# A change to a kernel

A Trainium2 kernel in raw Bass. Each change is traced through the code before it is run; then its result is given, and at the end why.

## The inputs

From the reference program:

~~~python
D_MODEL = 1024
BATCH = 1
SEQ = 128
DEPTH = 2
DEC_BATCH = 1
DEC_SEQ = 128
PAST_LEN = 128
GRID_W = 64
N_EVEN = (DEPTH + 1) // 2
N_ODD = DEPTH // 2
N_DIR = 2
HY_W = D_MODEL // 2
HY_ORDER = 2
HY_BANDS = 16
HY_EMB = 1 + 2 * HY_BANDS
HY_FF = 64
ML_W = D_MODEL // 2
ML_HEADS = 4
ML_HD = ML_W // ML_HEADS
ML_CHUNK = 64
EVEN_IN = 3 * HY_W + 4 * ML_W + N_DIR * 2 * ML_HEADS
ATT_HEADS = 16
ATT_HD = D_MODEL // ATT_HEADS
ATT_KV = 4
ATT_G = ATT_HEADS // ATT_KV
WINDOW = 128
QBLOCK = 128
ROPE_BASE = 10000.0
ODD_IN = (ATT_HEADS + 2 * ATT_KV) * ATT_HD
D_FF = 2816
N_EXPERTS = 8
TOP_K = 2
EPS = 1e-6
NEG = -1e30
kernel_name = "hyena_mlstm_swa_moe_diffusion_step"
~~~

The reference program's inputs, by name, type and shape:

~~~text
x_prompt: float32 [1, 128, 1024]
x_sample: float32 [1, 128, 1024]
state_C: float32 [1, 1, 2, 4, 128, 128]
state_n: float32 [1, 1, 2, 4, 128]
state_m: float32 [1, 1, 2, 4]
cache_k: float32 [1, 1, 4, 128, 64]
cache_v: float32 [1, 1, 4, 128, 64]
c: float32 [1, 1024]
c_ctx: float32 [1024]
norm1_g: float32 [2, 1024]
norm2_g: float32 [2, 1024]
w_ada: float32 [2, 1024, 6144]
b_ada: float32 [2, 6144]
ev_w_in: float32 [1, 1024, 3600]
ev_conv: float32 [1, 3, 1536]
hy_w1: float32 [1, 33, 64]
hy_b1: float32 [1, 64]
hy_w2: float32 [1, 64, 64]
hy_b2: float32 [1, 64]
hy_w3: float32 [1, 64, 2048]
hy_freq: float32 [1, 2, 64]
hy_d: float32 [1, 2, 512]
ml_b_gate: float32 [1, 2, 2, 4]
ml_norm_g: float32 [1, 4, 128]
ev_w_out: float32 [1, 1024, 1024]
ff_w1: float32 [1, 1024, 2816]
ff_w3: float32 [1, 1024, 2816]
ff_w2: float32 [1, 2816, 1024]
at_w_qkv: float32 [1, 1024, 1536]
at_q_g: float32 [1, 64]
at_k_g: float32 [1, 64]
at_sink: float32 [1, 16]
at_w_out: float32 [1, 1024, 1024]
moe_w_router: float32 [1, 1024, 8]
moe_b_router: float32 [1, 8]
moe_w1: float32 [1, 8, 1024, 2816]
moe_w3: float32 [1, 8, 1024, 2816]
moe_w2: float32 [1, 8, 2816, 1024]
~~~

## The kernel

This version passes the check below. Parts that the changes do not touch are left out, as marked.

~~~python
from contextlib import ExitStack, nullcontext
import concourse.bass as bass
import numpy as np
from concourse import mybir
ALU = mybir.AluOpType
ACT = mybir.ActivationFunctionType
F32 = mybir.dt.float32
F32R = mybir.dt.float32r
I32 = mybir.dt.int32
AX = mybir.AxisListType.X
P = 128
D = 1024
KD = D // P
G = 2
T = 128
HW = 512
NH = 4
HD = 128
NDIR = 2
FF = 2816
NE = 8
QH, KV, AHD = 16, 4, 64
ROWS = 40
TW = 256
RAW = 4
RAWX = 6
SPL = 3
NCH = FF // TW
NFW = 3 * NCH
HALFK = KD // 2
XB = 4
EPS = 1e-6
NEG = -1e30
TWO_PI = 2.0 * np.pi
RND = float(1.5 * 2 ** 23)
CONST_COLS = {}
def _columns():
    at = 0
    for name, n in (("ident", P), ("prefix", P), ("mask", 2 * P), ("iota", 2 * P), ("shift", 2 * P),
                    ("fc", P), ("fsn", P), ("fs0", P), ("fd", P), ("gc", P), ("gs0", P), ("gd", P),
                    ("ic", P), ("is", P), ("decay", HW), ("zt", P), ("cos", 32), ("sin", 32), ("tri", 64),
                    ("eps", 1), ("one", 1), ("pair", G), ("spread", 2 * G * ROWS)):
        CONST_COLS[name] = (at, n)
        at += n
    return at
NCONST = _columns()
def constants():
    c = np.zeros((P, NCONST), np.float64)
    def put(name, a):
        at, n = CONST_COLS[name]
        c[:a.shape[0], at:at + n] = a.reshape(a.shape[0], n)
    i = np.arange(P)
    put("ident", np.eye(P))
    put("prefix", (i[:, None] <= i[None, :]).astype(float))
    put("mask", np.stack([np.where(i[:, None] <= i[None, :], 0, NEG),
                          np.where(i[:, None] >= i[None, :], 0, NEG)], 1))
    put("iota", np.broadcast_to(np.arange(2 * P)[None], (P, 2 * P)).copy())
    put("shift", np.stack([(i[:, None] == i[None, :] - 1), (i[:, None] == i[None, :] + 1)], 1).astype(float))
    n2 = 2 * T
    ang = 2 * np.pi * ((i[:, None] * i[None, :]) % n2) / n2
    alt = (-1.0) ** i
    cosm, sinm = np.cos(ang), -np.sin(ang)
    sin_ny, cos_ny = sinm.copy(), cosm.copy()
    sin_ny[:, 0] = alt
    cos_ny[:, 0] = alt
# ... lines 66 to 91 left out
    j = np.arange(NE)
    put("tri", np.broadcast_to((j[None, :] < j[:, None]).astype(float)[None], (P, NE, NE)).copy())
    put("eps", np.full((P, 1), EPS))
    put("one", np.ones((P, 1)))
# ... lines 96 to 104 left out
def trunk(nc, a, o):
    with ExitStack() as ctx:
        ctx.enter_context(nc.allow_non_contiguous_dma(reason="vectors of at most 4 KB into columns"))
        def sb(name, shape, dt=F32):
            return ctx.enter_context(nc.sbuf_tensor(name, shape, dt))
        def sem(name):
            return ctx.enter_context(nc.semaphore(name))
        bank = [ctx.enter_context(nc.psum_tensor(f"bank{i}", [P, 512], F32)) for i in range(8)]
        raw = sb("raw", [P, RAW, 2048])
        cst = sb("cst", [P, NCONST])
        x = sb("x", [P, G, D])
        x_hi = sb("x_hi", [P, KD, G * T], F32R)
        x_lo = sb("x_lo", [P, KD, G * T], F32R)
        w_hi = sb("w_hi", [P, SPL, 2048], F32R)
        w_lo = sb("w_lo", [P, SPL, 2048], F32R)
        xn = sb("xn", [P, G, D])
        Gb = sb("Gb", [P, G, D])
        stage = sb("stage", [2 * G, 2, 512])
        condT = sb("condT", [P, KD, G])
        cond_hl = sb("cond_hl", [P, KD, 2 * G], F32R)
        cond_h0 = sb("cond_h0", [P, KD, 2 * G], F32R)
        warmed = sb("warmed", [P, 8])
        adac = sb("adac", [P, P])
        modc = sb("modc", [P, 2, 6, KD, G])
        sca = sb("sca", [P, 4, KD, G])
        ones = sb("ones", [P, P])
        ssq = sb("ssq", [P, 8])
        rt = sb("rt", [P, 8])
        rstd = sb("rstd", [P, 8])
        gb = sb("gb", [ROWS, 2])
        m0 = sb("m0", [ROWS, 1])
        cols = sb("cols", [P, 4, 64])
        sml = sb("sml", [P, 256])
        hyp = sb("hyp", [64, 64 + 8])
        hyw1 = sb("hyw1", [33, 64])
        nst = sb("nst", [P, 16])
        msm = sb("msm", [P, 96])
        mlx = sb("mlx", [ROWS, 2])
        flag = sb("flag", [1, 1], I32)
        with nc.sbuf_tensor("arena", [P, 16896], F32) as arena:
            pass
        sb("arena_0", [P, 5120])
        PselT = [sb(f"selT{i}", [P, G * T], F32R) for i in range(2)]
        sb("arena_1", [P, 6144 - 5120 - 2 * G * T])
        y_hi = sb("y_hi", [P, D], F32R)
        y_lo = sb("y_lo", [P, D], F32R)
        sb("arena_2", [P, 12800 - 6144 - 2 * D])
        g_hi = sb("g_hi", [P, 2, TW], F32R)
        g_lo = sb("g_lo", [P, 2, TW], F32R)
        sb("arena_high", [P, 16896 - 12800 - 4 * TW])
        hF = Gb[:, :, :].rearrange("p g n -> p (g n)").rearrange("p (k n) -> p k n", k=KD)
        def C(name, rows=P):
            at, n = CONST_COLS[name]
            return cst[0:rows, at:at + n]
        ident = C("ident")
        modb = adac[:, 0:96].rearrange("p (l j) -> p l j", l=2)
        ngc = adac[:, 96:P].rearrange("p (n k) -> p n k", n=4)
        def ar(at, n):
            return arena[:, at:at + n]
        u = ar(0, 3072).rearrange("p (g n) -> p g n", g=G)
        convw = ar(3072, 4608).rearrange("p (w n) -> p w n", w=3)
        spec = ar(7680, 3072).rearrange("p (o i n) -> p o i n", o=2, i=3)
        vrow = ar(10752, 1024).rearrange("p (g n) -> p g n", g=G)
        sigo = ar(11776, 1024).rearrange("p (g n) -> p g n", g=G)
        qT = ar(12800, 1024).rearrange("p (h n) -> p h n", h=NH)
        kT = ar(13824, 1024).rearrange("p (h n) -> p h n", h=NH)
        hy1 = ar(14848, 2048).rearrange("p (i n) -> p i n", i=4)
        hyT = [Gb[:, :, :].rearrange("p g (i n) -> p (g i) n", i=2), hy1]
        taps = ar(10752, 2048).rearrange("p (i n) -> p i n", i=4)
        mags = ar(12800, 2048).rearrange("p (i n) -> p i n", i=4)
        hyhw3 = arena[0:64, 14848:16896]
        skip = Gb[0:1, 0, 0:1024]
        ada_rows = ar(7680, P)
        gcol = arena[0:16, 0:G * T]
        sinb = ar(0, 1024).rearrange("p (i n) -> p i n", i=8)
        rowq = hy1[0:ROWS, :, :].rearrange("p i n -> p (i n)").rearrange("p (i n) -> p i n", i=16)
        WT = ar(3072, 2048).rearrange("p (c n) -> p c n", c=16)
        ST = ar(5120, 2048).rearrange("p (c n) -> p c n", c=16)
# ... lines 183 to 192 left out
        ckd = ar(8704, 512).rearrange("p (v d n) -> p v d n", v=KV, d=2)
        ckT = [ar(c, 512).rearrange("p (v n) -> p v n", v=KV) for c in (9216, 5120)]
        kd = ar(3072, 1024).rearrange("p (g v d n) -> p g v d n", g=G, v=KV, d=2)
        cv = ar(9728, 256)
        Pb = [ar(9984, 1536), ar(11520, 1536)]
        PTb = [ar(13056, 1536), ar(14592, 1536)]
        qkg = ar(16128, 128)
        sinkb = ar(16256, 16)
        Psel = [ar(4096 + 256 * i, 256).rearrange("p (g n) -> p g n", g=G) for i in range(2)]
        acc = ar(8192, 2048).rearrange("p (g n) -> p g n", g=G)
        sa = [ar(10240 + 256 * i, 256) for i in range(2)]
        grow = [ar(10752 + 256 * i, 256) for i in range(2)]
        tmpf = ar(11264, 1024).rearrange("p (i n) -> p i n", i=2)
        rw = ar(12288, 512)
        tmpr = ar(14848, 1024).rearrange("p (i n) -> p i n", i=2)
        slot = [sem(f"slot{i}_filled") for i in range(RAWX)]
        ld_c = sem("ld_cond")
        ld_k = sem("ld_constants")
        ld_x = sem("ld_x")
        ld_a = sem("ld_adaln")
        ac_mm = sem("adaln_constants_turned")
        ac_t = sem("adaln_constants_taken")
        ld_h = sem("ld_hyena")
        ld_h2 = sem("ld_hyena_skip")
        ld_g = sem("ld_gate_rows")
        ld_cw = sem("ld_conv")
        ld_n = sem("ld_states")
        ld_C = [sem("ld_state_C_forward"), sem("ld_state_C_backward")]
        ld_mg = sem("ld_mlstm_gain")
        ld_at = sem("ld_attention")
        ld_r = sem("ld_router")
        pz = sem("pool_zeroed")
        dve = sem("dve_chain")
        act = sem("act_chain")
        stored = sem("outputs_stored")
        stored_st = sem("states_stored")
        stored_kv = sem("keys_values_stored")
        cond_ok = sem("cond_silu")
        ada_stg = sem("ada_rows_staged")
        ada_col = sem("ada_columns_made")
# ... lines 233 to 247 left out
        hT_d = sem("modulated_by_dve")
        cond_s = sem("cond_split")
        tj_t = sem("projection_taken")
        g_rows = sem("gate_rows_ready")
# ... lines 252 to 325 left out
        def columns(w, c0, n):
            return [w[:, c0:c0 + n].rearrange("(k p) n -> p k n", p=P)]
        def halves(w, c0, n=512):
            t = columns(w, c0, n)[0]
            return [t[:, 0:HALFK, :], t[:, HALFK:KD, :]]
        base_q, base_v, base_o, base_g = 3 * HW, 3 * HW + 2 * HW, 3 * HW + 3 * HW, 3 * HW + 4 * HW
        NB = 6 * D // 512
# ... lines 333 to 345 left out
        WOUT = len(stream)
# ... lines 347 to 349 left out
        QKV_BLOCKS = (2, 0, 1)
# ... lines 351 to 354 left out
        AOUT = QKV0 + 6
        MOE0 = QKV0 + len(late)
        GATHERS = NE + 1
        assert XB * NFW % RAWX == 0 and NE * NFW % RAWX == 0 and XB * NFW % SPL == 0 and NE % XB == 0
        def split_tile(n, k):
            return [t[:, n % SPL, :].rearrange("p (k n) -> p k n", k=k) for t in (w_hi, w_lo)]
        def raw_slot(n, p=None):
            if n < MOE0:
                s, fills = n % RAW, n // RAW + 1
            else:
                s = (n - MOE0) % RAWX
                fills = (n - MOE0) // RAWX + 1
                if s < RAW:
                    s = (MOE0 + s) % RAW
                    fills += len(range(s, MOE0, RAW))
            place = raw[:, s, :] if s < RAW else ar(2048 * (s - RAW), 2048)
            return place, slot[s], plus(p, XB * NFW // RAWX * 32, 32 * fills)
        def tile_columns(n):
            return 16 * KD if n == IN0 else 2048
        def high_of(eng, n, p=None):
            place, filled, count = raw_slot(n, p)
            eng.wait_ge(filled, count)
            if n >= SPL:
                eng.wait_ge(used, plus(p, XB * NFW, n - SPL + 1))
            c = slice(0, tile_columns(n))
            nc.scalar.copy(w_hi[:, n % SPL, c], place[:, c]).then_inc(hi_ok, 1)
        def low_of(eng, n, p=None):
            eng.wait_ge(hi_ok, plus(p, XB * NFW, n + 1))
            c = slice(0, tile_columns(n))
            nc.vector.tensor_tensor(w_lo[:, n % SPL, c], raw_slot(n)[0][:, c], w_hi[:, n % SPL, c].bitcast(F32),
                                    ALU.subtract).then_inc(lo_ok, 1)
        MODULATED = (0, 2, 3, 5)
        def inputs_split(s):
            return 4 * min(s + 1, 5)
        X0 = inputs_split(5)
        def last_tile(t):
            if t < 5:
                return IN0 + t
            return IN0 + 6 + 2 * ((t - 5) // 2) if t < 15 else QKV0 + 1 + 2 * ((t - 15) // 2)
        def out_bank(n):
            return bank[n % 4]
        def ada_bank(m):
            return bank[m % 2 if m < NB else 0]
        FFN0 = (G, None, 0, FF0)
        def expert(p, i, r):
            e = r * NE + i
            return (1, p, G * NCH + NCH * e, MOE0 + NFW * e)
        def plus(p, step, n):
            return n if p is None else p * step + n
        def next_expert(eng, p, i):
            return eng.If(p < NE // XB - 1) if i == XB - 1 else nullcontext()
        def n_unit(f, c, g=0):
            return plus(f[1], XB * NCH, f[2] + f[0] * c + g + 1)
        def n_split(f, i):
            return plus(f[1], XB * NFW, f[3] + i + 1)
        def at_a(c):
            return 3 * c - (c > 0)
        def at_b(c):
            return 3 * c + (c == 0)
        def at_w(c):
            return min(3 * c + 4, NFW - 1)
        def order():
            for c in range(NCH):
                yield "A", c
                yield "B", c
                if c:
                    yield "W", c - 1
            yield "W", NCH - 1
        for n_, (kind_, c_) in enumerate(order()):
            assert n_ == {"A": at_a, "B": at_b, "W": at_w}[kind_](c_)
        def unit_at(f, c, g):
            b = g if f[0] == G else c % 2
            return b, bank[b], bank[2 + g] if f[0] == G else bank[6 + b]
        STATE_STORES = 16 * (NDIR + 2)
# ... lines 429 to 431 left out
            def load_rows(n, src):
                if n >= RAW:
                    sp.wait_ge(lo_ok, n - RAW + 1)
                k, w = src.shape[1] // 2, src.shape[2]
                place, filled, _ = raw_slot(n)
                for h in range(2):
                    sp.dma_start(place[:, k * w * h:k * w * (h + 1)].rearrange("p (k n) -> p k n", k=k),
                                 src[:, k * h:k * (h + 1), :]).then_inc(filled, 16)
            def load(n, kind, c, w1, w3, w2):
                place, filled, _ = raw_slot(n)
                cols_, rows_ = slice(TW * c, TW * c + TW), slice(HALFK * (kind == "B"), HALFK * (kind == "B") + HALFK)
                if kind == "W":
                    for i in range(2):
                        sp.dma_start(place[:, D * i:D * i + D], w2(2 * c + i)).then_inc(filled, 16)
                else:
                    t = place.rearrange("p (k n) -> p k n", k=HALFK)
                    sp.dma_start(t[:, :, 0:TW], w1(rows_, cols_)).then_inc(filled, 16)
                    sp.dma_start(t[:, :, TW:2 * TW], w3(rows_, cols_)).then_inc(filled, 16)
# ... lines 450 to 487 left out
        def _(pool):
            gp = nc.gpsimd
            gp.memset(cond_h0[:, :, G:2 * G].bitcast(F32), 0.0).then_inc(cond_s, 1)
            gp.dma_start(hyw1[:], a["hy_w1"][0]).then_inc(ld_h, 16)
            gp.dma_start(hyp[:, 0:64], a["hy_w2"][0]).then_inc(ld_h, 16)
# ... lines 493 to 504 left out
            for d in range(NDIR):
# ... lines 506 to 510 left out
                gp.dma_start(nst[:, 4 * d:4 * d + 4], a["state_n"][0, 0, d].rearrange("h n -> n h")
                             ).then_inc(ld_n, 16)
            gp.dma_start(msm[:, 0:64].rearrange("p (k n) -> p k n", k=KD),
                         a["moe_w_router"][0].rearrange("(k p) n -> p k n", p=P)).then_inc(ld_r, 16)
            gp.dma_start(msm[:, 64:72], a["moe_b_router"].to_broadcast([P, NE])).then_inc(ld_r, 16)
# ... lines 516 to 528 left out
                other = slice(0, 64) if odd else slice(64, 128)
                gp.memset(akT[odd][other], 0.0).then_inc(az, 1)
                gp.memset(ckT[odd][other], 0.0).then_inc(az, 1)
            for d in range(2):
                gp.dma_start(ckd[:, :, d, :], a["cache_k"][0, 0].rearrange("v s n -> s v n")).then_inc(ld_at, 16)
            gp.dma_start(cv.rearrange("p (v n) -> p v n", v=KV), a["cache_v"][0, 0].rearrange("v s n -> s v n")
                         ).then_inc(ld_at, 16)
            gp.dma_start(qkg[:, 0:64], a["at_q_g"].to_broadcast([P, AHD])).then_inc(ld_at, 16)
            gp.dma_start(qkg[:, 64:128], a["at_k_g"].to_broadcast([P, AHD])).then_inc(ld_at, 16)
            gp.dma_start(sinkb, a["at_sink"].to_broadcast([P, QH])).then_inc(ld_at, 16)
        @block.scalar
        def _(eng):
            sc = nc.scalar
            n_chain = [0]
            def link(ins):
                n_chain[0] += 1
                ins.then_inc(act, 1)
                eng.wait_ge(act, n_chain[0])
            eng.dma_start(condT[:, :, 0:1], a["c_ctx"].rearrange("(k p a) -> p k a", p=P, a=1)).then_inc(ld_c, 16)
            eng.dma_start(condT[:, :, 1:2], a["c"].rearrange("a (k p) -> p k a", p=P)).then_inc(ld_c, 16)
            eng.wait_ge(ld_c, 32)
            link(sc.activation(condT[:], condT[:], ACT.Silu))
            sc.copy(cond_hl[:, :, 0:G], condT[:]).then_inc(cond_ok, 1)
            sc.copy(cond_h0[:, :, 0:G], condT[:]).then_inc(cond_s, 1)
            def high(n):
                high_of(eng, n)
            def stage_row(m):
                eng.wait_ge(used, (2 * m if m < NB else ADA1 + 2 * (m - NB)) + 2)
                if m >= 2:
                    eng.wait_ge(ada_col, m - 1)
                sc.copy(stage[:, m % 2, :], ada_bank(m)[0:2 * G, :]).then_inc(ada_stg, 1)
            def after_fill(i):
                if i % 2:
                    stage_row(NB + i // 2)
                high(ADA1 + i + SPL)
            n_warm = [0]
            def warm(fn):
                n_warm[0] += 1
                sc.activation(warmed[:, n_warm[0]:n_warm[0] + 1], C("one"), fn)
            def norm_root(i):
                if i:
                    warm(ACT.Sqrt)
                if i == 0:
                    eng.wait_ge(ld_x, 32)
                    eng.wait_ge(ld_k, 16)
                for g in range(G):
                    if i == 2:
# ... lines 576 to 581 left out
            def take_turned(s, norm):
                if norm is None:
                    for q in range(4):
                        g, h = q // 2, q % 2
                        eng.wait_ge(turned, 4 * s + q + 1)
                        sc.copy(x_hi[:, 4 * h:4 * h + 4, T * g:T * g + T],
                                bank[4 + q][:, :].rearrange("p (j n) -> p j n", j=4)).then_inc(x_h, 1)
                    return
# ... lines 590 to 592 left out
                for h in range(2):
# ... lines 594 to 599 left out
                    if s < 5:
                        k4 = slice(4 * h, 4 * h + 4)
                        eng.wait_ge(hT_a, n + h + 1)
                        sc.copy(x_hi[:, k4, 0:T], hF[:, k4, 0:T]).then_inc(x_h, 1)
                        eng.wait_ge(hT_d, n + h + 1)
                        sc.copy(x_hi[:, k4, T:2 * T], hF[:, k4, T:2 * T]).then_inc(x_h, 1)
            def gate_rows_out(s):
                for q in range(4):
                    eng.wait_ge(gbm, 4 * s + q + 1)
                    sc.copy(Gb[:, q // 2, 512 * (q % 2):512 * (q % 2) + 512], bank[4 + q][:, :]).then_inc(gbt, 1)
            def ffn_high(f, i):
                high_of(eng, f[3] + i, f[1])
            def silu(f, c):
                eng.wait_ge(used, n_split(f, at_b(c)))
                for g in range(f[0]):
                    b, up, _ = unit_at(f, c, g)
                    if f is not FFN0 or c > 0:
                        eng.wait_ge(h_g, n_unit(f, c - (1 if f is FFN0 else 2), g))
                    sc.activation(sa[b], up[:, 0:TW], ACT.Silu).then_inc(h_sa, 1)
            def hidden_high(f, c):
                for g in range(f[0]):
                    b, _, turn = unit_at(f, c, g)
                    eng.wait_ge(h_t, n_unit(f, c, g))
                    sc.copy(g_hi[:, b, :], turn[:, 0:TW]).then_inc(gh_ok, 1)
            def chunk(f, c):
                if c:
                    hidden_high(f, c - 1)
                if c:
                    ffn_high(f, 3 * c + 2)
                if c == 0:
                    ffn_high(f, 3)
                silu(f, c)
                if 0 < c < NCH - 1:
                    ffn_high(f, 3 * c + 3)
                if c < NCH - 1:
                    ffn_high(f, 3 * c + 4)
            high(0)
            eng.dma_start(cst[:], a["constants"]).then_inc(ld_k, 16)
            high(1)
            high(2)
            for m in range(NB):
                high(2 * m + 3)
                if m == 0:
                    eng.dma_start(x[:, 0, :], a["x_prompt"][0]).then_inc(ld_x, 16)
                    eng.dma_start(x[:, 1, :], a["x_sample"][0]).then_inc(ld_x, 16)
                stage_row(m)
                high(2 * m + 4)
                if m == 4:
                    norm_root(0)
                if m in (5, 6):
                    n = m - 5
                    eng.wait_ge(f_arg, n + 1)
                    sc.activation(sinb[0:64, 4 + n, :], sinb[0:64, 3, :], ACT.Sin).then_inc(f_sin, 1)
                if m == 7:
                    eng.wait_ge(f_tap, 1)
                    for q in range(4):
                        ins = sc.activation(mags[:, q, :], taps[:, q, :], ACT.Abs)
                    ins.then_inc(f_abs, 1)
                if m >= NB - 2:
                    for q in ((0, 1) if m == NB - 2 else (2, 3, 4, 5)):
                        eng.wait_ge(f_spec, q + 1)
                        sc.copy(spec[:, q // 3, q % 3, :], bank[4 + q % 2][:, :]).then_inc(f_spt, 1)
            eng.wait_ge(f_nrm, 2)
            take_turned(0, 0)
            def take_proj(j, fn):
                eng.wait_ge(used, last_tile(j) + 1)
                fn(bank[j % 3]).then_inc(tj_t, 1)
            def take_gates(b):
                return sc.copy(gcol, b[0:16, 0:G * T])
            def two_heads(dst, i):
                return lambda b: sc.copy(dst[:, 2 * i:2 * i + 2, :], b[:, :].rearrange("p (h n) -> p h n", h=2))
            def pair(t, n, fn):
                high(n + SPL)
                take_proj(t, lambda b: fn(0, b))
                take_proj(t + 1, lambda b: fn(1, b))
                high(n + SPL + 1)
            def block_of(dst, c0):
                return lambda g, b: sc.copy(dst[:, g, c0:c0 + 512], b[:, :])
            take_proj(0, take_gates)
            high(IN0 + 3)
# ... lines 680 to 718 left out
            for d in range(NDIR):
                eng.wait_ge(cs_ok, d + 1)
                sc.copy(cout[:, d, :], bank[4 + d][:, :]).then_inc(cs_t, 1)
            sc.copy(sml[:, 240:248], bank[3][:, 288:296]).then_inc(cs_t, 1)
            eng.wait_ge(hs_q, 1)
            sc.activation(sml[:, 40:48], sml[:, 32:40], ACT.Sqrt, bias=C("eps"), scale=1.0 / HD).then_inc(hs_r, 1)
# ... lines 725 to 748 left out
            def take_qkv(w):
                def take(g, b):
                    n = 512 if w < 2 else 256
                    sc.activation(sqs[:, g, 512 * w:512 * w + n], b[:, 0:n], ACT.Square)
                    return sc.copy(qkv[:, g, 512 * w:512 * w + 512], b[:, :])
                return take
            def take_queries(w):
                for g in range(G):
                    eng.wait_ge(at_t, 3 + 2 * w + g + 1)
                    sc.copy(aqT[:, 4 * w:4 * w + 4, T * g:T * g + T],
                            bank[4 + 2 * g + w][:, :].rearrange("p (j n) -> p j n", j=4)).then_inc(at_ta, 1)
            stats = sml[:, 0:48].rearrange("p (g n) -> p g n", g=G)
# ... lines 761 to 778 left out
            for v in range(KV):
# ... lines 780 to 791 left out
                for q in range(3):
                    n = 3 * v + q
                    eng.wait_ge(pt_mm, n + 1)
                    if v >= 2 and q == 0:
                        eng.wait_ge(pv_mm, v - 1)
                    sc.copy(PTb[v % 2][:, 512 * q:512 * q + 512], bank[6 + n % 2][:, :]).then_inc(pt_t, 1)
            take_turned(4, None)
            for n in range(AOUT + 3, AOUT + 6):
# ... lines 800 to 805 left out
            for q in range(4):
                eng.wait_ge(hr_mm, q + 1)
                sc.copy(xn[:, q // 2, 512 * (q % 2):512 * (q % 2) + 512], bank[4 + q][:, :]).then_inc(hr_t, 1)
            eng.wait_ge(r_l, 1)
            sc.activation(rw[:, 16:32], rw[:, 16:32], ACT.Exp).then_inc(r_e, 1)
            warm(ACT.Silu)
            gate_rows_out(3)
            def gather(n0, par, p=None, step=0):
                for q in range(2):
                    eng.wait_ge(gj, plus(p, 3 * step, 3 * n0 + q + 1))
                    sc.copy(x_hi[:, 4 * q:4 * q + 4, T * par:T * par + T],
                            bank[2 + q][:, :].rearrange("p (k n) -> p k n", k=4)).then_inc(x_h, 1)
                eng.wait_ge(gj, plus(p, 3 * step, 3 * n0 + 3))
                sc.copy(PselT[par][:], bank[7][:, 0:G * T]).then_inc(gj_t, 1)
            def experts(r):
                if r:
# ... lines 822 to 824 left out
                with eng.Fori(0, NE // XB) as p:
                    for i in range(XB):
# ... lines 827 to 835 left out
                        eng.wait_ge(used, n_split(f, NFW - 1))
                        sc.copy(y_hi[:, 0:512], bank[4][:, :])
                        sc.copy(y_hi[:, 512:D], bank[5][:, :]).then_inc(y_a, 1)
                        with next_expert(eng, p, i):
                            ffn_high(f, NFW + 2)
# ... lines 841 to 845 left out
            eng.wait_ge(fin, 1)
            for g, name in enumerate(("y_prompt", "y_sample")):
                eng.dma_start(o[name][0], x[:, g, :]).then_inc(stored, 16)
        @block.vector
        def _(eng):
            v_ = nc.vector
            n_chain = [0]
            def link(ins):
                n_chain[0] += 1
                ins.then_inc(dve, 1)
                eng.wait_ge(dve, n_chain[0])
            def bc(ap, n):
                return ap.unsqueeze(len(ap.shape)).to_broadcast([*ap.shape, n])
            link(v_.memset(mlx[:], 0.0))
            def low(n0, n1=None):
                for n in range(n0, n0 + 1 if n1 is None else n1):
                    low_of(eng, n)
            eng.wait_ge(cond_ok, 1)
            v_.tensor_tensor(cond_hl[:, :, G:2 * G], condT[:], cond_hl[:, :, 0:G].bitcast(F32), ALU.subtract
                             ).then_inc(cond_s, 1)
            def range_reduce(n):
                s = sinb[0:64, :, :]
                link(v_.tensor_scalar(s[:, 1, :], s[:, 0, :], 1.0 / TWO_PI, RND, ALU.mult, ALU.add))
                link(v_.tensor_scalar(s[:, 1, :], s[:, 1, :], RND, None, ALU.subtract))
                c1 = float(np.float32(6.28125))
                c2 = float(np.float32(1.9350051879882812e-03))
                c3 = float(TWO_PI - 6.28125 - 1.9350051879882812e-03)
                link(v_.scalar_tensor_tensor(s[:, 2, :], s[:, 1, :], -c1, s[:, 0, :], ALU.mult, ALU.add))
                link(v_.scalar_tensor_tensor(s[:, 0, :], s[:, 1, :], -c2, s[:, 2, :], ALU.mult, ALU.add))
                link(v_.scalar_tensor_tensor(s[:, 2, :], s[:, 1, :], -c3, s[:, 0, :], ALU.mult, ALU.add))
                v_.tensor_scalar(s[:, 3, :], s[:, 2, :], -3.1415925, 3.1415925, ALU.max, ALU.min).then_inc(f_arg, 1)
            low(0, 9)
            eng.wait_ge(ac_mm, 1)
            v_.tensor_copy(adac[:], bank[3][:, 3 * P:4 * P]).then_inc(ac_t, 1)
            low(9, 12)
            eng.wait_ge(ld_h, 16 * 6)
            for n in range(2):
                eng.wait_ge(f_mm, n + 1)
# ... lines 884 to 908 left out
            def mod_columns(l):
                eng.wait_ge(ada_col, NB * (l + 1))
                link(v_.tensor_tensor(modc[:, l].rearrange("p a k g -> p (a k) g"),
                                      bank[2][:, P * l:P * l + 96].rearrange("p (m g) -> p m g", g=G),
                                      bc(modb[:, l, :], G), ALU.add))
                for i in range(2):
                    ins = v_.scalar_tensor_tensor(sca[:, l + 2 * i], modc[:, l, 1 + 3 * i], 1.0,
                                                  bc(ngc[:, l + 2 * i, :], G), ALU.add, ALU.mult)
                ins.then_inc(modc_ok, 1)
            def norm_rows(i):
                for g in range(G):
                    c = slice(2 * i + g, 2 * i + g + 1)
                    eng.wait_ge(n_rt, 2 * i + g + 1)
                    link(v_.reciprocal(rstd[:, c], rt[:, c]))
                    v_.tensor_scalar(xn[:, g, :], x[:, g, :], rstd[:, c], None, ALU.mult).then_inc(rows_ok, 1)
            def take_turned(s, norm):
                if norm is None:
                    for q in range(4):
# ... lines 927 to 929 left out
                        v_.tensor_tensor(x_lo[:, part[0], part[1]], bank[4 + q][:, :].rearrange("p (j n) -> p j n", j=4),
                                         x_hi[:, part[0], part[1]].bitcast(F32), ALU.subtract).then_inc(x_l, 1)
                    return
                l, part = norm % 2, 3 * (norm // 2)
                for h in range(2):
# ... lines 935 to 942 left out
                    if s < 5:
                        k4 = slice(4 * h, 4 * h + 4)
                        for g in range(G):
                            c = slice(T * g, T * g + T)
                            eng.wait_ge(x_h, inputs_split(s) - 3 + 2 * h + g)
                            v_.tensor_tensor(x_lo[:, k4, c], hF[:, k4, c], x_hi[:, k4, c].bitcast(F32), ALU.subtract
                                             ).then_inc(x_l, 1)
                if s < 5:
                    eng.wait_ge(x_l, inputs_split(s))
            def gate_source(s):
                l, part = s // 2, 2 + 3 * (s % 2)
                for g in range(G):
                    ins = v_.tensor_copy(Gb[:, g, :].rearrange("p (k n) -> p k n", k=KD),
                                         bc(modc[:, l, part, :, g], P))
                ins.then_inc(gbs, 1)
            def add_projection(n0, s):
                eng.wait_ge(gbt, 4 * (s + 1))
                w0 = WOUT if s == 0 else AOUT
                low(w0 + 3, w0 + 5)
                for i in range(4):
                    n, g, c = n0 + i, i % 2, slice(512 * (i // 2), 512 * (i // 2) + 512)
                    eng.wait_ge(used, w0 + 2 * (i // 2) + 2)
                    link(v_.tensor_tensor(tmpr[:, g, :], out_bank(n)[:, :], Gb[:, g, c], ALU.mult))
                    v_.tensor_tensor(x[:, g, c], x[:, g, c], tmpr[:, g, :], ALU.add).then_inc(ro_t, 1)
                    if i == 1:
                        low(w0 + 5)
# ... lines 969 to 1003 left out
            def conv_taps(c):
                w, g = c // 2, c % 2
                uc = u[:, g, HW * w:HW * w + HW]
                eng.wait_ge(tj_t, 9 + c + 1)
                if c >= 2:
                    eng.wait_ge(cv_mm, c - 1)
                for i in range(2):
                    ins = v_.tensor_tensor(hyT[0][:, 2 * (c % 2) + i, :], uc, convw[:, 2 * i, HW * w:HW * w + HW],
                                           ALU.mult)
                ins.then_inc(cw_ok, 1)
                eng.wait_ge(cw_ok, c + 1)
                link(v_.tensor_tensor(uc, uc, convw[:, 1, HW * w:HW * w + HW], ALU.mult))
            def conv_sum(c):
                w, g = c // 2, c % 2
                uc = u[:, g, HW * w:HW * w + HW]
                eng.wait_ge(cv_mm, c + 1)
                v_.tensor_tensor(uc, uc, bank[1][:, :], ALU.add).then_inc(cv_ok, 1)
# ... lines 1021 to 1040 left out
            def heads(ap):
                return ap.rearrange("p (h n) -> p h n", h=NH)
# ... lines 1043 to 1118 left out
            def ffn_low(f, i):
                low_of(eng, f[3] + i, f[1])
            def gated(f, c):
                for g in range(f[0]):
                    b, up, _ = unit_at(f, c, g)
                    eng.wait_ge(h_sa, n_unit(f, c, g))
                    v_.tensor_tensor(grow[b], sa[b], up[:, TW:2 * TW], ALU.mult).then_inc(h_g, 1)
            def hidden_low(f, c):
                for g in range(f[0]):
                    b, _, turn = unit_at(f, c, g)
                    eng.wait_ge(gh_ok, n_unit(f, c, g))
                    v_.tensor_tensor(g_lo[:, b, :], turn[:, 0:TW], g_hi[:, b, :].bitcast(F32), ALU.subtract
                                     ).then_inc(gl_ok, 1)
            def chunk(f, c):
                if c:
                    hidden_low(f, c - 1)
                if c:
                    ffn_low(f, 3 * c + 2)
                if c == 0:
                    ffn_low(f, 3)
                gated(f, c)
                if 0 < c < NCH - 1:
                    ffn_low(f, 3 * c + 3)
                if c < NCH - 1:
                    ffn_low(f, 3 * c + 4)
# ... lines 1144 to 1261 left out
            L, E = rw[:, 0:16].rearrange("p (g e) -> p g e", g=G), rw[:, 16:32].rearrange("p (g e) -> p g e", g=G)
# ... lines 1263 to 1274 left out
            link(v_.tensor_reduce(top, L, AX, ALU.max))
            v_.tensor_tensor(E, L, bc(top, NE), ALU.subtract).then_inc(r_l, 1)
            for g in range(G):
                Li = L[:, g, :].unsqueeze(2).to_broadcast([P, NE, NE])
# ... lines 1279 to 1308 left out
            def selector(par, r, e):
                for g in range(G):
                    ins = v_.tensor_scalar(Psel[par][:, g, :], C("iota")[:, P * r:P * r + P],
                                           place[:, g, bass.ds(e + 1, 1)], None, ALU.is_equal)
                ins.then_inc(p_ok, 1)
            def gather(n0, par, p=None, step=0):
                for q in range(2):
                    eng.wait_ge(x_h, plus(p, 2 * step, X0 + 2 * n0 + q + 1))
                    dst = slice(4 * q, 4 * q + 4), slice(T * par, T * par + T)
                    v_.tensor_tensor(x_lo[:, dst[0], dst[1]], bank[2 + q][:, :].rearrange("p (k n) -> p k n", k=4),
                                     x_hi[:, dst[0], dst[1]].bitcast(F32), ALU.subtract).then_inc(x_l, 1)
            def combined(n0, p, step, e, h):
                for q in (2 * h, 2 * h + 1):
                    c = slice(512 * (q % 2), 512 * (q % 2) + 512)
                    eng.wait_ge(cb, plus(p, 4 * step, 4 * n0 + q + 1))
                    v_.scalar_tensor_tensor(acc[:, h, c], bank[2 + q % 2][:, :], gates[:, h, bass.ds(e, 1)],
                                            acc[:, h, c], ALU.mult, ALU.add).then_inc(cb_t, 1)
            def experts(r):
# ... lines 1327 to 1333 left out
                with eng.Fori(0, NE // XB) as p:
                    for i in range(XB):
# ... lines 1336 to 1350 left out
                        for h in range(2):
                            c = slice(512 * h, 512 * h + 512)
                            ins = v_.tensor_tensor(y_lo[:, c], bank[4 + h][:, :], y_hi[:, c].bitcast(F32), ALU.subtract)
                        ins.then_inc(y_d, 1)
                        with next_expert(eng, p, i):
# ... lines 1356 to 1370 left out
        def _(eng):
            pe = nc.tensor
            def mm(out, lhsT, rhs, start, stop):
                return pe.matmul(out, lhsT, rhs, start=start, stop=stop)
            def split3(out, hi, lo, w_h, w_l, tokens_held, first, last):
                if tokens_held:
                    mm(out, hi, w_h, first, False)
                    mm(out, hi, w_l, False, False)
                    return mm(out, lo, w_h, False, last)
                mm(out, w_h, hi, first, False)
                mm(out, w_h, lo, False, False)
                return mm(out, w_l, hi, False, last)
            def ada_main(i):
                n = i if i < 2 * NB else ADA1 + i - 2 * NB
                m = i // 2
                eng.wait_ge(lo_ok, n + 1)
                if i % 2 == 0 and m >= NB:
                    eng.wait_ge(ada_stg, m)
                elif i % 2 == 0 and m >= 2:
                    eng.wait_ge(ada_stg, m - 1)
                w_h, w_l = split_tile(n, HALFK)
                for kk in range(HALFK):
                    k = HALFK * (i % 2) + kk
                    mm(ada_bank(m)[0:2 * G, :], cond_hl[:, k, :], w_h[:, kk, :], k == 0, False)
                    ins = mm(ada_bank(m)[0:2 * G, :], cond_h0[:, k, :], w_l[:, kk, :], False, k == KD - 1)
                ins.then_inc(used, 1)
            def ada_cols(m):
                l, at = m // NB, m % NB
                eng.wait_ge(ada_stg, m + 1)
                for j in range(4):
                    c = P * l + 2 * (4 * at + j)
                    ins = mm(bank[2][:, c:c + 2], stage[:, m % 2, P * j:P * j + P], C("pair", 2 * G), True, True)
                ins.then_inc(ada_col, 1)
            eng.wait_ge(cond_s, 3)
            for i in range(2 * NB):
                ada_main(i)
                if i == 2:
                    eng.wait_ge(ld_k, 16)
                if i and i % 2 == 0:
                    ada_cols(i // 2 - 1)
                if i == 6:
                    eng.wait_ge(ld_a, 48)
                    pe.transpose(bank[3][:, 3 * P:4 * P], ada_rows, ident).then_inc(ac_mm, 1)
                if i == 9:
                    eng.wait_ge(ld_h, 16 * 6)
                    eng.wait_ge(ac_t, 1)
                    mm(bank[3][0:64, 0:P], hyw1[:], C("zt", 33), True, True).then_inc(f_mm, 1)
                if i == 12:
                    eng.wait_ge(f_sin, 1)
                    mm(bank[3][0:64, P:2 * P], hyp[:, 0:64], sinb[0:64, 4, :], True, True).then_inc(f_mm, 1)
                if i == 15:
                    eng.wait_ge(f_sin, 2)
# ... lines 1423 to 1441 left out
            def turn_rows(s):
                for q in range(4):
                    g, half = q // 2, q % 2
                    if half == 0:
                        eng.wait_ge(rows_ok, 2 * s + g + 1)
                    for j in range(4):
                        c = 512 * half + P * j
                        ins = pe.transpose(bank[4 + q][:, P * j:P * j + P], xn[:, g, c:c + P], ident)
                    ins.then_inc(turned, 1)
            def wait_inputs(s, i):
                first = 2 if s in MODULATED else 3
                eng.wait_ge(x_l, inputs_split(s) - (0 if i else 4 - first))
            def proj(t, n, width):
# ... lines 1455 to 1458 left out
                if width is None:
                    w_h, w_l = split_tile(n, KD)
                    for h in range(2):
                        c = slice(P * h, P * h + P)
                        for k in range(KD):
                            ins = split3(b[:, TW * h:TW * h + TW], x_hi[:, k, :], x_lo[:, k, :], w_h[:, k, c],
                                         w_l[:, k, c], False, k == 0, k == KD - 1)
                else:
                    w_h, w_l = (t_[:, n % SPL, 0:KD * width].rearrange("p (k n) -> p k n", k=KD) for t_ in (w_hi, w_lo))
                    for k in range(KD):
                        ins = split3(b[0:width, 0:G * T], x_hi[:, k, :], x_lo[:, k, :], w_h[:, k, :], w_l[:, k, :],
                                     False, k == 0, k == KD - 1)
                ins.then_inc(used, 1)
            def proj_pair(s, n, banks, ready):
                for i in range(2):
# ... lines 1474 to 1476 left out
                    for g in range(G):
                        if i == 0:
                            ready(g)
                        for kk in range(HALFK):
                            k, c = HALFK * i + kk, slice(T * g, T * g + T)
                            ins = split3(banks[g][:, :], x_hi[:, k, c], x_lo[:, k, c], w_h[:, kk, :], w_l[:, kk, :],
                                         True, k == 0, k == KD - 1)
                    ins.then_inc(used, 1)
            def in_pair(t, n):
                proj_pair(0 if t < 15 else 3, n, [bank[(t + g) % 3] for g in range(G)], lambda g: eng.wait_ge(tj_t, t + g - 2))
# ... lines 1487 to 1516 left out
            def fill(i):
                if i == 24:
                    eng.wait_ge(tj_t, 15)
                    eng.wait_ge(modc_ok, 1)
                ada_main(i)
                if i > 24 and i % 2 == 0:
                    ada_cols(i // 2 - 1)
# ... lines 1524 to 1593 left out
            def gate_rows(s):
                eng.wait_ge(gbs, s + 1)
                for q in range(4):
                    for j in range(4):
                        c = 512 * (q % 2) + P * j
                        ins = mm(bank[4 + q][:, P * j:P * j + P], Gb[:, q // 2, c:c + P], ident, True, True)
                    ins.then_inc(gbm, 1)
            def out_proj(n0, w0):
                for i in range(2):
                    n = n0 + 2 * i
                    def ready(g):
                        if n + g >= 4:
                            eng.wait_ge(ro_t, n + g - 3)
                        elif n + g == 2:
                            eng.wait_ge(modc_ok, 2)
                    proj_pair(1 if n0 == 0 else 4, w0 + 2 * i, [out_bank(n + g) for g in range(G)], ready)
# ... lines 1610 to 1631 left out
            def turn_hidden(f, c):
                for g in range(f[0]):
                    b, _, turn = unit_at(f, c, g)
                    eng.wait_ge(h_g, n_unit(f, c, g))
                    for j in range(2):
                        ins = pe.transpose(turn[:, P * j:P * j + P], grow[b][:, P * j:P * j + P], ident)
                    ins.then_inc(h_t, 1)
# ... lines 1639 to 1688 left out
            def turn_queries(w):
                eng.wait_ge(q_ok, w + 2)
                for g in range(G):
                    for j in range(4):
                        c = 512 * w + P * j
                        ins = pe.transpose(bank[4 + 2 * g + w][:, P * j:P * j + P], qkv[:, g, c:c + P], ident)
                    ins.then_inc(at_t, 1)
            def scores(v):
                b = 3 * (v % 2)
                if v >= 2:
                    eng.wait_ge(pv_t, v - 1)
                    eng.wait_ge(sc_e, v - 1)
                for part, g in enumerate((0, 1, 1)):
                    for i in range(4):
                        h = 4 * v + i
                        keys = ckT[h % 2][:, v, :] if part == 1 else akT[h % 2][:, v, T * g:T * g + T]
                        ins = mm(bank[b + part][:, P * i:P * i + P], aqT[:, h // 2, T * g:T * g + T], keys, True, True)
                ins.then_inc(sc_mm, 1)
# ... lines 1707 to 1714 left out
            for v in range(KV):
# ... lines 1716 to 1728 left out
                for h in range(4):
                    own = slice(1280 + AHD * v, 1280 + AHD * v + AHD)
                    PT = [PTb[v % 2][:, P * (4 * q + h):P * (4 * q + h) + P] for q in range(3)]
# ... lines 1732 to 1778 left out
            def combine(n0, p, step, r, par, h):
                if h == 0:
                    eng.wait_ge(gj_t, plus(p, step, (n0 + 1)))
                    eng.wait_ge(x_l, plus(p, 2 * step, X0 + 2 * (n0 + 1)))
                    eng.wait_ge(y_a, plus(p, step, n0 - r + 1))
                    eng.wait_ge(y_d, plus(p, step, n0 - r + 1))
                else:
                    eng.wait_ge(cb_t, plus(p, 4 * step, 4 * n0 + 2))
                for i in range(2):
                    sel_, c = PselT[par][:, T * h:T * h + T], slice(512 * i, 512 * i + 512)
                    mm(bank[2 + i][:, :], sel_, y_hi[:, c], True, False)
                    mm(bank[2 + i][:, :], sel_, y_lo[:, c], False, True).then_inc(cb, 1)
# ... lines 1791 to 1820 left out
_INS = ["x_prompt", "x_sample", "state_C", "state_n", "state_m", "cache_k", "cache_v", "c", "c_ctx",
# ... lines 1822 to 1824 left out
_OUTS = [("y_prompt", (1, T, D)), ("y_sample", (1, T, D)), ("C", (1, 1, NDIR, NH, HD, HD)), ("n", (1, 1, NDIR, NH, HD)),
         ("m", (1, 1, NDIR, NH)), ("k", (1, 1, KV, T, AHD)), ("v", (1, 1, KV, T, AHD))]
def kernel(**inputs):
# ... lines 1828 to 1831 left out
    for name in _INS + ["constants"]:
        arr = np.ascontiguousarray(inputs[name]) if name != "constants" else constants()
        arrays[f"in_{name}"] = arr
        ins[name] = nc.dram_tensor(f"in_{name}", arr.shape, mybir.dt.from_np(arr.dtype), kind="ExternalInput").ap()
    for name, shape in _OUTS:
        outs[name] = nc.dram_tensor(f"out_{name}", shape, F32, kind="ExternalOutput").ap()
# ... lines 1838 to 1841 left out
~~~

## The check

Each version is built for the chip and then run in the instruction-level simulator with its race detector on. The run must end, and the outputs must be finite and agree with the reference within bounds. A version can fail by a data race, a semaphore race, a deadlock, NaN or inf, wrong values, a read of memory that it has not written, or a refusal by the build. The simulator fills memory that was never written with NaN and refuses most reads of bytes that still belong to an earlier tile.

## Change 1, to the kernel above

~~~diff
--- before.py
+++ after.py
@@ -120,7 +120,6 @@
         xn = sb("xn", [P, G, D])
         Gb = sb("Gb", [P, G, D])
         stage = sb("stage", [2 * G, 2, 512])
-        condT = sb("condT", [P, KD, G])
         cond_hl = sb("cond_hl", [P, KD, 2 * G], F32R)
         cond_h0 = sb("cond_h0", [P, KD, 2 * G], F32R)
         warmed = sb("warmed", [P, 8])
@@ -157,6 +156,7 @@
             at, n = CONST_COLS[name]
             return cst[0:rows, at:at + n]
         ident = C("ident")
+        crow = arena[0:G * KD, 2048:2048 + P]
         modb = adac[:, 0:96].rearrange("p (l j) -> p l j", l=2)
         ngc = adac[:, 96:P].rearrange("p (n k) -> p n k", n=4)
         def ar(at, n):
@@ -208,6 +208,9 @@
         slot = [sem(f"slot{i}_filled") for i in range(RAWX)]
         ld_c = sem("ld_cond")
         ld_k = sem("ld_constants")
+        ld_i = sem("ld_identity")
+        cond_r = sem("cond_rows_silu")
+        cond_m = sem("cond_turned")
         ld_x = sem("ld_x")
         ld_a = sem("ld_adaln")
         ac_mm = sem("adaln_constants_turned")
@@ -544,12 +547,16 @@
                 n_chain[0] += 1
                 ins.then_inc(act, 1)
                 eng.wait_ge(act, n_chain[0])
-            eng.dma_start(condT[:, :, 0:1], a["c_ctx"].rearrange("(k p a) -> p k a", p=P, a=1)).then_inc(ld_c, 16)
-            eng.dma_start(condT[:, :, 1:2], a["c"].rearrange("a (k p) -> p k a", p=P)).then_inc(ld_c, 16)
+            eng.dma_start(cst[:, 0:P], a["constants"][:, 0:P]).then_inc(ld_i, 16)
+            eng.dma_start(crow[0:KD, :], a["c_ctx"].rearrange("(k p) -> k p", p=P)).then_inc(ld_c, 16)
+            eng.dma_start(crow[KD:2 * KD, :], a["c"].rearrange("a (k p) -> (a k) p", p=P)).then_inc(ld_c, 16)
+            eng.dma_start(cst[:, P:NCONST], a["constants"][:, P:NCONST]).then_inc(ld_k, 16)
             eng.wait_ge(ld_c, 32)
-            link(sc.activation(condT[:], condT[:], ACT.Silu))
-            sc.copy(cond_hl[:, :, 0:G], condT[:]).then_inc(cond_ok, 1)
-            sc.copy(cond_h0[:, :, 0:G], condT[:]).then_inc(cond_s, 1)
+            sc.activation(crow, crow, ACT.Silu).then_inc(cond_r, 1)
+            eng.wait_ge(cond_m, 1)
+            turned_c = bank[3][:, 0:G * KD].rearrange("p (g k) -> p k g", g=G)
+            sc.copy(cond_h0[:, :, 0:G], turned_c).then_inc(cond_s, 1)
+            sc.copy(cond_hl[:, :, 0:G], turned_c).then_inc(cond_ok, 1)
             def high(n):
                 high_of(eng, n)
             def stage_row(m):
@@ -634,7 +641,6 @@
                 if c < NCH - 1:
                     ffn_high(f, 3 * c + 4)
             high(0)
-            eng.dma_start(cst[:], a["constants"]).then_inc(ld_k, 16)
             high(1)
             high(2)
             for m in range(NB):
@@ -861,8 +867,8 @@
                 for n in range(n0, n0 + 1 if n1 is None else n1):
                     low_of(eng, n)
             eng.wait_ge(cond_ok, 1)
-            v_.tensor_tensor(cond_hl[:, :, G:2 * G], condT[:], cond_hl[:, :, 0:G].bitcast(F32), ALU.subtract
-                             ).then_inc(cond_s, 1)
+            v_.tensor_tensor(cond_hl[:, :, G:2 * G], bank[3][:, 0:G * KD].rearrange("p (g k) -> p k g", g=G),
+                             cond_hl[:, :, 0:G].bitcast(F32), ALU.subtract).then_inc(cond_s, 1)
             def range_reduce(n):
                 s = sinb[0:64, :, :]
                 link(v_.tensor_scalar(s[:, 1, :], s[:, 0, :], 1.0 / TWO_PI, RND, ALU.mult, ALU.add))
@@ -1401,6 +1407,9 @@
                     c = P * l + 2 * (4 * at + j)
                     ins = mm(bank[2][:, c:c + 2], stage[:, m % 2, P * j:P * j + P], C("pair", 2 * G), True, True)
                 ins.then_inc(ada_col, 1)
+            eng.wait_ge(ld_i, 16)
+            eng.wait_ge(cond_r, 1)
+            pe.transpose(bank[3][:, 0:G * KD], crow, ident[0:G * KD, 0:G * KD]).then_inc(cond_m, 1)
             eng.wait_ge(cond_s, 3)
             for i in range(2 * NB):
                 ada_main(i)
~~~

### Trace

1. The hunks, in order.
- `condT` ([128, 8, 2] F32, 64 bytes per partition) leaves SBUF.
- `crow = arena[0:16, 2048:2176]` is a new view of the arena.
- Semaphores `ld_i`, `cond_r` and `cond_m` are new.
- Scalar: `cst` is loaded in two pieces (0:128 on `ld_i`, the rest on `ld_k`). `c_ctx` and `c` load as rows into `crow`. Silu runs in place on `crow` and increments `cond_r`. After `cond_m`, two copies read `bank[3][:, 0:16]` into `cond_h0` and `cond_hl`, in the reverse of the old order.
- Scalar: the old `cst` load after `high(0)` goes.
- Vector: the first operand of the low-part subtraction becomes `bank[3][:, 0:16]`.
- Tensor: waits on `ld_i` and `cond_r`, then a transpose of `crow` into `bank[3][:, 0:16]` with `cond_m`, all before `cond_s >= 3`.

2. Removal of `condT`. The printed uses were the two DMAs, the Silu, the two copies and the vector subtraction; all are rewritten. The space total shrinks by 64 bytes. `arena` and the pieces `arena_0` onwards are all allocated after that point, so they shift together and the aliasing between `ar(...)` and `PselT`, `y_hi`, `g_hi` stays aligned.

3. Shapes and order of the rows. `a["c_ctx"]` was one-dimensional under `"(k p a)"`, and `"(k p) -> k p"` with p=128 gives [8, 128] for `crow[0:8]`. `a["c"]` under `"a (k p) -> (a k) p"` gives [8, 128] for `crow[8:16]`. So row 8g+k holds chunk k of condition g. Transposed, column 8g+k of partition p holds element 128k+p. `"p (g k) -> p k g"` with g=2 yields [128, 8, 2] with index (k, g), which matches `cond_hl[:, :, 0:G]`. First column: k=0, g=0 is column 0; middle: k=4, g=1 is column 12; last: k=7, g=1 is column 15. The old layout had g=0 for `c_ctx` and g=1 for `c`; the new one agrees.

4. Does anything else live at arena columns 2048:2176 that early? `sinb` covers 0:1024, `gcol` 0:256, `convw` starts at 3072, `ada_rows` at 7680, `taps` at 10752, `hyhw3` at 14848. `u` covers 0:3072, so it overlaps, as does the raw slot numbered 5 (2048:4096). That slot is reached only for `n >= MOE0`. `u` is filled by the projection takes, which wait on `used` values raised by tensor work issued after the transpose. The transpose's completion is also carried to Scalar by `cond_m`. Later overwriting is ordered. Some views and Pool loads are left out; the printed ones do not touch the range.

5. The two row loads. `ld_c` reaches 32 only after both have landed in full, since each adds 16. Per the Trainium skill's DMA page, an intermediate semaphore value says nothing about which bytes have landed; the wait here is for the whole sum of both, so no partial count can satisfy it. Silu then reads 16 x 128 written elements.

6. The constants. `_columns` puts `ident` first, so it lies at columns 0:128, exactly the `ld_i` piece. Does a reader of `ident` now rely on `ld_k` alone? The printed `ident` readers are on Tensor, whose stream opens with `eng.wait_ge(ld_i, 16)`. Columns such as `pair`, `zt` and `eps` belong to the other piece. Tensor still waits `ld_k` at i=2 before `ada_cols(0)` reads `pair`; Scalar waits `ld_k` in `norm_root(0)`. Each semaphore gets one DMA of 16. The pieces do not overlap. The load is issued earlier than before, and no earlier reader or writer of `cst` exists.

7. The transpose itself. Input [16, 128] F32 in SBUF at partition 0, identity `ident[0:16, 0:16]`, output [128, 16] F32 in PSUM: contraction 16, width 16. Only the 16 written partitions enter, so no NaN is drawn in. The same call on F32 appears for `ada_rows`. Output bytes are 64 per partition within one bank.

8. Ordering around it: Silu to Tensor by `cond_r`, whose increment is on the Silu. Transpose to Scalar by `cond_m`, on the transpose. The removed `link` took with it the wait between Silu and the copies; `cond_m` now stands there and is stronger. `n_chain` counts only calls to `link`, so the later `act` values shift by one consistently on Scalar; no printed line on another engine waits on `act`.

9. Can Scalar and Vector read `bank[3]` at once? That pair on one bank and quadrant is a collision even for reads. Scalar's order is `cond_h0` copy, then `cond_hl` copy with `cond_ok`. The skill's PSUM page gives the Scalar queue as strict FIFO, so the increment of the second copy comes after both reads. Vector begins its read behind `eng.wait_ge(cond_ok, 1)`. With the old order the `cond_h0` copy could have met Vector's read; the reversed order shuts that out.

10. When does Tensor next touch bank 3? At i=6 (`bank[3][:, 384:512]`) and i=9 (`bank[3][0:64, 0:128]`). Both follow `cond_s >= 3`. The three increments are Pool's memset, Scalar's `cond_h0` copy and Vector's subtraction, one each, so 3 needs all of them. Vector's increment also implies the `cond_hl` high copy. Early `ada_bank` uses are banks 0 and 1, and `ada_cols` uses bank 2. The only wait on `cond_s` needs the full sum, so no other increment can stand in.

11. Operand rules. Vector takes one PSUM input and one SBUF input, output F32R in SBUF. Scalar reads F32 PSUM and writes SBUF. DMA targets only SBUF. `crow[8:16]` begins at partition 8 only for a DMA; engine operands begin at partition 0. Values: high part rounded from the turned Silu, low part the difference, as before.

12. A cycle? Scalar waits on `cond_m`, Tensor on `ld_i` and `cond_r`, both produced by Scalar before that wait. Vector waits on `cond_ok`, after a `memset` that needs nothing. Pool's memset is first in its stream. Raw tile loads 0 to 3 need nothing from Scalar. The chain is linear: DMA, Silu, transpose, copies, subtraction, `ada_main(0)`.

13. Weighing. The riskiest new access is Vector's read of `bank[3]` beside Scalar's two reads; `eng.wait_ge(cond_ok, 1)` with the increment on the second copy closes it, and `cond_s >= 3` guards the later bank 3 writes. The residual doubt is the left-out use of arena columns 2048:2176 or of the name `condT`. The forecast is that the version will pass.

Verdict before the run: it passes the check (chance of passing: 93 in 100).

### Result

The version passed the check. It also gave the right result on a Trainium2 chip.

## Why change 1 passed

A near version failed with a data race:

~~~text
PsumBankConflict: PSUM bank conflict (core 0): DVE READ(bank3) and the earlier Activation READ(bank3) both use PSUM bank 3, partitions 0-31, and nothing orders them: the earlier instruction is Activation instruction #7 and engine DVE is only synchronized with Activation instructions through #6.
Prior Instruction I-3156 : ACT TensorCopy out=[dt.float32r@cond_h0_set:[[32, 128], [4, 8], [1, 2]]] in=[dt.float32@bank3_set:[[512, 128], [1, 8], [8, 2]]]  update:S[cond_split]++1
[cut]
~~~

From that version to this one:

~~~diff
--- before.py
+++ after.py
@@ -556,6 +556,6 @@
             eng.wait_ge(cond_m, 1)
             turned_c = bank[3][:, 0:G * KD].rearrange("p (g k) -> p k g", g=G)
+            sc.copy(cond_h0[:, :, 0:G], turned_c).then_inc(cond_s, 1)
             sc.copy(cond_hl[:, :, 0:G], turned_c).then_inc(cond_ok, 1)
-            sc.copy(cond_h0[:, :, 0:G], turned_c).then_inc(cond_s, 1)
             def high(n):
                 high_of(eng, n)
~~~

The place most easily broken is the pair of PSUM reads on bank 3. Scalar copies `turned_c` out of `bank[3][:, 0:16]` twice, and Vector reads the same columns for the low part. Vector is held only by `eng.wait_ge(cond_ok, 1)`, so `cond_ok` must not ride on an instruction before Scalar's last read of the bank. Here the `cond_h0` copy comes first and the `cond_hl` copy, with `.then_inc(cond_ok, 1)`, second.

The near version had them the other way round. Its message names the pair: a DVE read of bank 3 against Activation instruction #7, the `cond_h0_set` copy that updates `S[cond_split]`, with DVE synchronized only through #6. Vector was released one copy too early; the swap puts both reads inside what `cond_ok` covers.

The rule stands in the message and in the Trainium skill's PSUM page: two engines on one bank and quadrant collide, reads against reads included, so the semaphore must guard the bank. The kernel before the change was safe because Vector read `condT` in SBUF.

Later Tensor writes to bank 3, at i = 6 and i = 9, follow `eng.wait_ge(cond_s, 3)`, whose three increments are the Pool memset, the `cond_h0` copy and the Vector subtraction.

The trace in hindsight. The forecast was right. Step 9 decided it: it named the two Scalar reads beside Vector's read of bank 3, quoted the wait, and said that the reversed order shuts the conflict out, which the near run bears out. Its ground for the order of the two Scalar reads is the strict FIFO queue; the message agrees by counting DVE's synchronization through an Activation instruction number. Step 4 rested partly on left-out arena views at columns 2048:2176, and step 13 kept that doubt together with a left-out use of `condT`. The simulator pass and the right result on the chip settle both for this kernel.

To carry over. When an operand moves from SBUF to a PSUM bank that two engines read, check that the semaphore releasing the second engine is incremented by the first engine's last access to that bank (or by a later compute instruction or drain of that engine), not by an earlier one.
